# A change to a kernel

A Trainium2 kernel in Tile for eight cores. Each change is traced through the code before it is run; then its result is given, and at the end why.

## The inputs

From the reference program:

~~~python
D_MODEL = 1024
BATCH = 1
SEQ = 512
DEPTH = 2
HEAD_DIM = 64
N_HEADS = D_MODEL // HEAD_DIM
N_KV = 4
HPG = N_HEADS // N_KV
Q_WIDTH = N_HEADS * HEAD_DIM
KV_WIDTH = N_KV * HEAD_DIM
CMP_LEN = 32
CMP_STRIDE = 16
CMP_HIDDEN = 256
SLC_LEN = 64
N_SELECT = 16
NSA_WINDOW = 512
NSA_QBLK = 64
NSA_IN = Q_WIDTH + 6 * KV_WIDTH + 3 * N_HEADS
NSA_SPLITS = (Q_WIDTH, Q_WIDTH + KV_WIDTH, Q_WIDTH + 2 * KV_WIDTH, Q_WIDTH + 3 * KV_WIDTH,
              Q_WIDTH + 4 * KV_WIDTH, Q_WIDTH + 5 * KV_WIDTH, Q_WIDTH + 6 * KV_WIDTH)
SWA_WINDOW = 128
SWA_QBLK = 128
N_BUCKETS = 32
MAX_DISTANCE = 128
N_EXPERTS = 16
N_GROUPS = 4
EXPERTS_PER_GROUP = N_EXPERTS // N_GROUPS
TOP_K = 2
D_EXPERT = 256
N_A_LAYERS = max(1, DEPTH // 2)
N_B_LAYERS = DEPTH - N_A_LAYERS
ALPHA = (2.0 * DEPTH) ** 0.25
BETA = (8.0 * DEPTH) ** -0.25
LN_EPS = 1e-5
NEG = -1e30
ATTN_SCALE = HEAD_DIM ** -0.5
kernel_name = 'nsa_swa_sink_yoco_grouped_moe'
_drawn_inputs = setup_float32
def setup_float32(seed: int = 0) -> dict:
    key = jax.random.key(0)
    ks = jax.random.split(key, 24)
    D = D_MODEL
    nrm = lambda k, shape, s: jax.random.normal(k, shape, jnp.float32) * s
    return {
        'x': nrm(ks[0], (BATCH, SEQ, D), 1.0),
        'c': nrm(ks[1], (BATCH, D), 1.0),
        'nsa_w_in': nrm(ks[2], (N_A_LAYERS, D, NSA_IN), D ** -0.5),
        'cmp_k_w1': nrm(ks[3], (N_A_LAYERS, CMP_LEN * HEAD_DIM, CMP_HIDDEN), (CMP_LEN * HEAD_DIM) ** -0.5),
        'cmp_k_w2': nrm(ks[4], (N_A_LAYERS, CMP_HIDDEN, HEAD_DIM), CMP_HIDDEN ** -0.5),
        'cmp_v_w1': nrm(ks[5], (N_A_LAYERS, CMP_LEN * HEAD_DIM, CMP_HIDDEN), (CMP_LEN * HEAD_DIM) ** -0.5),
        'cmp_v_w2': nrm(ks[6], (N_A_LAYERS, CMP_HIDDEN, HEAD_DIM), CMP_HIDDEN ** -0.5),
        'cmp_k_pos': nrm(ks[7], (N_A_LAYERS, CMP_LEN, HEAD_DIM), 0.1),
        'cmp_v_pos': nrm(ks[8], (N_A_LAYERS, CMP_LEN, HEAD_DIM), 0.1),
        'nsa_w_out': nrm(ks[9], (N_A_LAYERS, Q_WIDTH, D), Q_WIDTH ** -0.5 * BETA),
        'swa_w_q': nrm(ks[10], (N_B_LAYERS, D, Q_WIDTH), D ** -0.5),
        'swa_sinks': nrm(ks[11], (N_B_LAYERS, N_HEADS), 0.5),
        'swa_w_out': nrm(ks[12], (N_B_LAYERS, Q_WIDTH, D), Q_WIDTH ** -0.5 * BETA),
        'shared_w_kv': nrm(ks[13], (D, 2 * KV_WIDTH), D ** -0.5),
        'rel_bias': nrm(ks[14], (N_BUCKETS, N_HEADS), 0.5),
        'router_w': nrm(ks[15], (D, N_EXPERTS), D ** -0.5),
        'router_b': nrm(ks[16], (N_EXPERTS,), 0.01),
        'moe_w_gate': nrm(ks[17], (DEPTH, N_EXPERTS, D, D_EXPERT), D ** -0.5),
        'moe_w_up': nrm(ks[18], (DEPTH, N_EXPERTS, D, D_EXPERT), D ** -0.5),
        'moe_w_down': nrm(ks[19], (DEPTH, N_EXPERTS, D_EXPERT, D), D_EXPERT ** -0.5 * BETA),
        'ada_w': nrm(ks[20], (DEPTH, D, 6 * D), 0.1 * D ** -0.5),
        'ada_b': nrm(ks[21], (DEPTH, 6 * D), 0.02),
        'ln_g': 1.0 + nrm(ks[22], (DEPTH, 2, D), 0.02),
        'ln_b': nrm(ks[23], (DEPTH, 2, D), 0.02),
    }
def setup_float32(seed=0):
    import zlib
    import numpy as np
    out = dict(_drawn_inputs(seed))
    spreads = {}
    factors = {'cmp_k_pos': 14.961, 'swa_sinks': 8.0}
    for name, (base, spread) in spreads.items():
        noise = np.random.default_rng([zlib.crc32(name.encode()), seed]).standard_normal(out[name].shape)
        drawn = base * np.exp(spread * noise) if base else spread * noise
        out[name] = __import__('jax').numpy.asarray(drawn.astype(out[name].dtype))
    for name, factor in factors.items():
        out[name] = (out[name] * factor).astype(out[name].dtype)
    return out
def setup_inputs():
    return {k: jnp.asarray(v).astype(jnp.bfloat16) for k, v in setup_float32(0).items()}
~~~

## The kernel

This version passes the check below. Parts that the changes do not touch are left out, as marked.

~~~python
import numpy as np
import ml_dtypes
import concourse.bass as bass
from concourse import mybir
BF = mybir.dt.bfloat16
F32 = mybir.dt.float32
ALU = mybir.AluOpType
ACT = mybir.ActivationFunctionType
AX = mybir.AxisListType
GROUPS = [list(range(8))]
ALPHA = 4.0 ** 0.25
LN_EPS = 1e-5
NEGV = -1e30
CORES = ("core_a", "core_b", "hbm")
def input_shard_spec():
    return {
        "c": (None, CORES),
        "ada_w": (None, CORES, None),
        "moe_w_gate": (None, CORES, None, None),
        "moe_w_up": (None, CORES, None, None),
        "moe_w_down": (None, CORES, None, None),
    }
def _bucket(d):
    d = np.asarray(d)
    df = np.maximum(d, 1).astype(np.float32)
    large = 16 + (np.log(df / np.float32(16)) / np.float32(np.log(128 / 16)) * np.float32(16)).astype(np.int32)
    large = np.minimum(large, 31)
    return np.where(d < 16, np.maximum(d, 0), large)
def _consts():
    bf = ml_dtypes.bfloat16
    eye = np.eye(128, dtype=np.float32)
    ident = np.concatenate([eye, eye[::-1]], axis=1).astype(bf)
    onehot = np.zeros((32, 512), np.float32)
    i = np.arange(512)
    onehot[_bucket(511 - i), i] = 1.0
    sel = np.zeros((16, 16, 128), np.float32)
    for e in range(16):
        sel[e, e, :] = 1.0
    mask1 = np.zeros((8, 192), np.float32)
    mask1[0, :128] = NEGV
    mask1[1, :64] = NEGV
    lower = np.zeros((4, 4, 4), np.float32)
    for a in range(4):
        for b in range(a):
            lower[:, a, b] = 1.0
    gw = np.array([4.0, 3.0, 2.0, 1.0], np.float32)
    small = np.concatenate([lower.reshape(1, 64), gw.reshape(1, 4)], axis=1)
    return {
        "ident": ident,
        "onehot": onehot.astype(bf),
        "sel": sel.reshape(16, 2048).astype(bf),
        "mask1": mask1.astype(bf),
        "small": small.astype(np.float32),
    }
def kernel(tc, ins, outs):
    _body(tc, ins, outs[0])
def _body(tc, ins, out, dbg=None):
    nc = tc.nc
    K = {k: nc.inline_tensor(v, name="k_" + k) for k, v in _consts().items()}
    pid = nc.partition_id()
    from contextlib import ExitStack
    with ExitStack() as es:
        W = es.enter_context(tc.sbuf_pool(name="w", bufs=1))
        S = es.enter_context(tc.sbuf_pool(name="s", bufs=1))
        T = es.enter_context(tc.sbuf_pool(name="t", bufs=2))
        PB = es.enter_context(tc.psum_pool(name="pb", bufs=4))
        PT_ = es.enter_context(tc.psum_pool(name="pt", bufs=3))
        PA = es.enter_context(tc.psum_pool(name="pa", bufs=1))
        DR = es.enter_context(tc.tile_pool(name="dr", bufs=1, space=bass.MemoryType.DRAM))
        def big(shape, dt=F32):
            return PB.tile(shape, dt, name="big", tag="big")
        def trp(shape, dt=BF):
            return PT_.tile(shape, dt, name="tr", tag="tr")
        sy = nc.sync
        ET = mybir.EngineType
        es.enter_context(tc.manual_schedule(engines={ET.SP, ET.PE, ET.Activation, ET.DVE}))
        sc_ = nc.scalar
        warm = S.tile([1, 1], F32, name="warm")
        nc.vector.memset(warm[:], 1.0)
        warm2 = S.tile([1, 1], F32, name="warm2")
        ident2 = S.tile([128, 256], BF, name="ident2")
        sc_.dma_start(out=ident2[:], in_=K["ident"][:, :])
        ident = ident2[:, 0:128]
        antij = ident2[:, 128:256]
        nc.scalar.activation(warm2[:], warm[:], ACT.Tanh)
        onehot = S.tile([32, 512], BF, name="onehot")
        sc_.dma_start(out=onehot[:], in_=K["onehot"][:, :])
        c_sb = S.tile([128, 1], BF, name="c_sb")
        sy.dma_start(out=c_sb[:], in_=ins["c"][:, :].rearrange("o p -> p o"), allow_slow_non_contiguous=True)
        ada_w = ins["ada_w"]
        ada0 = W.tile([128, 6144], BF, name="ada0", tag="ada")
        sy.dma_start(out=ada0[:, 0:2048], in_=ada_w[0, :, 0:2048])
        rb_w = S.tile([32, 18], BF, name="rb_w")
        sy.dma_start(out=rb_w[:, 0:16], in_=ins["rel_bias"][:, :])
        sy.dma_start(out=rb_w[:, 16:18], in_=ins["rel_bias"][:, bass.ds(pid * 2, 2)])
        x_sb = W.tile([128, 4, 1024], BF, name="x_sb", tag="x")
        xv = ins["x"][0, :, :].rearrange("(t p) d -> p t d", p=128)
        for t in range(2):
            sy.dma_start(out=x_sb[:, 2 * t:2 * t + 2, :], in_=xv[:, 2 * t:2 * t + 2, :])
        gid = pid // 2
        w_in = ins["nsa_w_in"]
        def wcols(start, n):
            return w_in[0, :, bass.ds(start, n)].rearrange("(k p) c -> p k c", p=128)
        w_q = W.tile([128, 8, 128], BF, name="w_q0")
        w_k = W.tile([128, 8, 2, 128], BF, name="w_k0")
        w_c = W.tile([128, 8, 128], BF, name="w_c0")
        w_v = W.tile([128, 8, 176], BF, name="w_v0")
        def kvcol(s):
            return 1024 + 256 * s + gid * 64
        ve = nc.vector
        qz = [S.tile([128, 512], BF, name=f"qz{h}") for h in range(2)]
        vp = S.tile([128, 4, 2, 192], BF, name="vp")
        vc = S.tile([64, 128], BF, name="vc")
        gk = S.tile([128, 2, 32], BF, name="gk")
        gv = S.tile([128, 2, 2, 32], BF, name="gv")
        vrow = S.tile([18, 1056], BF, name="vrow")
        ones = S.tile([128, 128], BF, name="ones")
        qd = S.tile([128, 8, 128], BF, name="qd")
        w1row = S.tile([16, 256], BF, name="w1row")
        ve.memset(vrow[:, 512:1056], NEGV)
        ve.memset(w1row[:], NEGV)
        ve.memset(qz[0][64:128, :], 0.0)
        ve.memset(qz[1][0:64, :], 0.0)
        ve.memset(vp[:, :, :, 0:64], 0.0)
        ve.memset(vp[:, :, :, 128:192], 0.0)
        cth = S.tile([128, 1], F32, name="cth")
        nc.scalar.activation(cth[:], c_sb[:], ACT.Tanh, scale=0.5)
        ct2 = S.tile([128, 1], F32, name="ct2")
        nc.vector.scalar_tensor_tensor(ct2[:], cth[:], 1.0, c_sb[:], ALU.add, ALU.mult)
        cond = S.tile([128, 1], BF, name="cond")
        nc.vector.tensor_scalar(cond[:], ct2[:], 0.5, None, ALU.mult)
        def ada_mm(ps, o, src, c0, c1):
            for ct in range(c0, c1):
                nc.tensor.matmul(ps[:, o + ct - c0:o + ct - c0 + 1], lhsT=src[:, ct * 128:(ct + 1) * 128],
                                 rhs=cond[:], start=True, stop=True, skip_group_check=True)
        def gather(*pairs, pat="R p f -> S p R f", how="repeat"):
            with tc.collective(replica_groups=GROUPS, shared_outs=[e for _, e in pairs], sems=len(pairs)) as cc:
                incs = [cc.remote_dma_broadcast_einops(e, m, remote_sem=cc.sems[i], **{how: pat}) for i, (m, e) in enumerate(pairs)]
                for i, (m, e) in enumerate(pairs):
                    cc.wait_inc(cc.sems[i], incs[i], acquire=[e])
        A2A = "R p S f -> S p R f"
        def keep_warm(n, acc=False):
            d = PA.tile([128, 512], F32, name="d", tag="acc") if acc else big([128, 512])
            for _ in range(n):
                nc.tensor.matmul(d[:], lhsT=ident, rhs=strip[0][:, 0:512], start=True, stop=True, skip_group_check=True)
        def table(func):
            nc.scalar.activation(warm2[:], warm[:], func)
        adps = PA.tile([128, 16], F32, name="adps", tag="acc")
        ada_mm(adps, 0, ada0, 0, 16)
        admA = S.tile([128, 16], F32, name="admA")
# ... lines 151 to 155 left out
        vdr = DR.tile([18, 1056], BF, name="vdr")
        w1dr = DR.tile([16, 256], BF, name="w1dr")
        par1 = S.tile([96, 128], BF, name="par1")
        sc_.dma_start(out=par1[:], in_=ins["ada_b"][:, :].rearrange("l (c p) -> (l c) p", p=128))
        sc_.dma_start(out=vdr[:], in_=vrow[:])
        adeA = S.tile([128, 8, 16], F32, name="adeA")
        dmz = DR.tile([1, 16], F32, name="dmz")
        sy.dma_start(out=dmz[:], in_=admA[0:1, :])
        gather((admA[:], adeA[:]))
        for kh in range(2):
            sy.dma_start(out=w_q[:, 4 * kh:4 * kh + 4, :], in_=wcols(pid * 128, 128)[:, 4 * kh:4 * kh + 4, :])
        sy.dma_start(out=w_k[:, :, 0, 0:64], in_=wcols(kvcol(2), 64))
        for b, s in ((0, 3), (1, 5)):
            sy.dma_start(out=w_v[:, :, b * 64:(b + 1) * 64], in_=wcols(kvcol(s), 64))
        sy.dma_start(out=w_v[:, :, 128:176], in_=w_in[0, :, 2560:2608].rearrange("(k p) c -> p k c", p=128))
        strip = [S.tile([128, 912], BF, name=f"strip{h}") for h in range(2)]
# ... lines 172 to 176 left out
        sy.dma_start(out=w_k[:, :, 1, 0:64], in_=wcols(kvcol(4), 64))
        w1 = W.tile([128, 32, 256], BF, name="w1", tag="w1")
        for b, nm in ((0, "cmp_k_w1"), (1, "cmp_v_w1")):
            sy.dma_start(out=w1[64 * b:64 * b + 64, :, :], in_=ins[nm][0, :, :].rearrange("(l d) h -> d l h", d=64))
        w2k = S.tile([128, 2, 128], BF, name="w2k")
        w2v = S.tile([128, 2, 64], BF, name="w2v")
        sy.dma_start(out=w2k[:, :, 0:64], in_=ins["cmp_k_w2"][0, :, :].rearrange("(m p) d -> p m d", p=128))
        sy.dma_start(out=w2v[:], in_=ins["cmp_v_w2"][0, :, :].rearrange("(m p) d -> p m d", p=128))
        sy.dma_start(out=ada0[:, 2048:6144], in_=ada_w[0, :, 2048:6144])
        xo_sb = S.tile([64, 1024], BF, name="xo_sb")
        sy.dma_start(out=xo_sb[:], in_=ins["x"][0, bass.ds(pid * 64, 64), :])
        wo = [W.tile([128, 8, 1024], BF, name="wo0", tag="wo")]
        wov = ins["nsa_w_out"][0, :, :].rearrange("(r p) n -> p r n", p=128)
        for h in range(4):
            sy.dma_start(out=wo[0][:, 2 * h:2 * h + 2, :], in_=wov[:, 2 * h:2 * h + 2, :])
        rw_b = S.tile([128, 8, 16], BF, name="rw_b")
        sy.dma_start(out=rw_b[:], in_=ins["router_w"][:, :].rearrange("(k p) e -> p k e", p=128))
        rbias_b = S.tile([64, 16], BF, name="rbias_b")
        sy.dma_start(out=rbias_b[:], in_=ins["router_b"][:].partition_broadcast(64))
        sel = S.tile([16, 256], BF, name="sel")
        sy.dma_start(out=sel[:], in_=K["sel"][:, bass.ds(pid * 256, 256)])
        small = S.tile([64, 68], F32, name="small")
        sy.dma_start(out=small[:], in_=K["small"][0, :].partition_broadcast(64))
        wg, wu, wd = {}, {}, {}
        def load_gu(l, e):
            wg[l, e] = W.tile([128, 8, 256], BF, name=f"wg{l}{e}", tag=f"wg{e}")
            wu[l, e] = W.tile([128, 8, 256], BF, name=f"wu{l}{e}", tag=f"wu{e}")
            sy.dma_start(out=wg[l, e][:], in_=ins["moe_w_gate"][l, e, :, :].rearrange("(k p) h -> p k h", p=128))
            sy.dma_start(out=wu[l, e][:], in_=ins["moe_w_up"][l, e, :, :].rearrange("(k p) h -> p k h", p=128))
        def load_d(l, es=(0, 1)):
            if l not in wd:
                wd[l] = W.tile([128, 2, 2, 1024], BF, name=f"wd{l}", tag="wd" if l == 0 else "ada")
            for e in es:
                sy.dma_start(out=wd[l][:, e], in_=ins["moe_w_down"][l, e, :, :].rearrange("(m p) n -> p m n", p=128))
        load_gu(0, 0)
        w_kv = W.tile([128, 8, 512], BF, name="w_kv", tag="x")
        ada1 = W.tile([128, 6144], BF, name="ada1", tag="ada")
        w_q1 = W.tile([128, 8, 1024], BF, name="w_q1", tag="w1")
        wq1v = ins["swa_w_q"][0, :, :].rearrange("(k p) c -> p k c", p=128)
        def load_wq1(h):
            sy.dma_start(out=w_q1[:, 2 * h:2 * h + 2, :], in_=wq1v[:, 2 * h:2 * h + 2, :])
        hT = W.tile([128, 8, 512], BF, name="hT", tag="hT")
# ... lines 219 to 226 left out
        parT = S.tile([128, 192], F32, name="parT")
# ... lines 228 to 232 left out
        adaT = S.tile([128, 96], F32, name="adaT")
        nc.vector.tensor_reduce(adaT[:, 0:16], adeA[:].rearrange("p r c -> p c r"), axis=AX.X, op=ALU.add)
        nc.vector.tensor_tensor(adaT[:, 0:16], adaT[:, 0:16], adab[:, 0:16], ALU.add)
        sc1 = S.tile([128, 8], F32, name="sc1")
# ... lines 237 to 244 left out
        par2 = S.tile([96, 128], BF, name="par2")
# ... lines 246 to 249 left out
        def proj(lhs_of_k):
            p = big([128, 512])
            for k in (0, 2, 1, 3, 4, 6, 5, 7):
                nc.tensor.matmul(p[:], lhsT=lhs_of_k(k), rhs=hT[:, k, :], start=(k == 0), stop=(k == 7))
            return p
# ... lines 255 to 263 left out
        kT = [S.tile([128, 512], BF, name=f"kT{b}") for b in range(2)]
        gth = S.tile([128, 4, 48], F32, name="gth")
        gsel = S.tile([128, 4, 3, 2], F32, name="gsel")
        def k_proj(b):
            pk = proj(lambda k: w_k[:, k, b, :])
            nc.scalar.copy(kT[b][:], pk[:])
        def v_proj(ts):
            for t in ts:
                pv = trp([128, 176], F32)
                for k in range(8):
                    nc.tensor.matmul(pv[:], lhsT=hT[:, k, t * 128:(t + 1) * 128], rhs=w_v[:, k, :], start=(k == 0), stop=(k == 7))
                nc.vector.tensor_copy(vp[:, t, :, 64:128], pv[:, 0:128].rearrange("p (b d) -> p b d", b=2))
                nc.scalar.activation(gth[:, t, :], pv[:, 128:176], ACT.Tanh, scale=0.5)
        def gates0():
            gview = gth[:].rearrange("p t (b h) -> p t b h", b=3)
            nc.vector.tensor_scalar(gsel[:], gview[:, :, :, bass.ds(pid * 2, 2)], 1.0, 0.5, ALU.add, ALU.mult)
        NK = [(qt + 1) * 128 for qt in range(4)]
        pe_, mx, sm, rs, ptT = {}, {}, {}, {}, {}
        po = PA.tile([128, 4, 128], F32, name="po", tag="acc")
        started = set()
        sps0 = {}
        def s_mm(qt, b):
            nk = NK[qt]
            per = 1 if nk > 256 else 2
            sps0[qt, b] = []
            for h0 in range(0, 2, per):
                sp = big([128, 512])
                sps0[qt, b].append(sp)
                for ii in range(per):
                    h = h0 + ii
                    o = sp[:, ii * nk:(ii + 1) * nk]
                    nc.tensor.matmul(o, lhsT=qz[h][:, qt * 128:(qt + 1) * 128], rhs=kT[b][:, 0:nk], start=True, stop=False, skip_group_check=True)
                    nc.tensor.matmul(o, lhsT=antij, rhs=strip[h][:, 384 - qt * 128:512], start=False, stop=True, skip_group_check=True)
        def s_sm(qt, b):
# ... lines 298 to 300 left out
            pe_[u] = T.tile([128, 2, 512], BF, name="pt", tag="pt", bufs=5)
            mx[u] = S.tile([128, 2], F32, name=f"mx{qt}{b}")
            sm[u] = S.tile([128, 2], F32, name=f"sm{qt}{b}")
# ... lines 304 to 309 left out
        def s_unit(qt, b):
            s_mm(qt, b)
            s_sm(qt, b)
        def n_unit(qt, b, pool=False):
            u = qt, b
            nk = NK[qt]
            rs[u] = S.tile([128, 2], F32, name=f"rs{qt}{b}")
            nc.vector.reciprocal(rs[u][:], sm[u][:])
            nc.vector.tensor_tensor(rs[u][:], rs[u][:], gsel[:, qt, 1 + b, :], ALU.mult)
            if pool:
                nc.gpsimd.tensor_tensor(pe_[u][:, :, 0:nk], pe_[u][:, :, 0:nk], rs[u][:].unsqueeze(2).to_broadcast([128, 2, nk]), ALU.mult)
                return
            for h in range(2):
                nc.vector.tensor_scalar(pe_[u][:, h, 0:nk], pe_[u][:, h, 0:nk], rs[u][:, h:h + 1], None, ALU.mult)
        def tp_unit(qts, b, eng):
# ... lines 325 to 331 left out
            t = T.tile([128, 8, 128], BF, name="ptT", tag="ptT", bufs=4)
            if eng == "a":
                nc.scalar.copy(t[:, 0:o], tp[:, 0:o])
            else:
                nc.vector.tensor_copy(t[:, 0:o], tp[:, 0:o])
# ... lines 337 to 340 left out
        def pv_unit(qt, b):
            for h in range(2):
                for kb in range(qt + 1):
                    lv = vp[:, kb, b, 64:192] if h == 0 else vp[:, kb, b, 0:128]
                    nc.tensor.matmul(po[:, qt, :], lhsT=lv, rhs=ptT[qt, b][:, h * (qt + 1) + kb, :], start=(qt not in started), stop=False, skip_group_check=True)
                    started.add(qt)
        pcm = []
        def c_part(j):
            if j == 0:
                pcm.extend(trp([128, 2, 32], F32) for _ in range(2))
            m, lh = j // 2, j % 2
            for l in range(16 * lh, 16 * lh + 16):
                for b in range(2):
                    nc.tensor.matmul(pcm[b][:, m, 0:31], lhsT=w1[64 * b:64 * b + 64, l, m * 128:(m + 1) * 128],
                                     rhs=kblk[64 * b:64 * b + 64, l, 0:31], start=(l == 0), stop=(l == 31),
                                     skip_group_check=True)
        nc.tensor.matmul(po[:].rearrange("p t q -> p (t q)"), lhsT=ident[64:128, :], rhs=qz[0][64:128, :], start=True, stop=False, skip_group_check=True)
        started.update(range(4))
        pq = proj(lambda k: w_q[:, k, :])
        nc.scalar.mul(qz[0][0:64, :], pq[0:64, :], 0.125)
        nc.vector.tensor_scalar(qz[1][64:128, :], pq[64:128, :], 0.125, None, ALU.mult)
        k_proj(0)
        v_proj((0, 1))
# ... lines 364 to 371 left out
        kblk = S.tile([128, 32, 32], BF, name="kblk")
        for lh in range(2):
            nc.vector.tensor_tensor(
                kblk[:, 16 * lh:16 * lh + 16, 0:31],
                pc[:, :].rearrange("p (n l) -> p l n", l=16)[:, :, lh:lh + 31],
                posT[:, 16 * lh:16 * lh + 16].unsqueeze(2).to_broadcast([128, 16, 31]), ALU.add)
        s_unit(1, 0)
        s_unit(0, 0)
# ... lines 380 to 390 left out
        sy.dma_start(out=w_kv[:], in_=ins["shared_w_kv"][:, :].rearrange("(k p) c -> p k c", p=128))
        load_wq1(0)
        pcx = [p[:, :, 0:31] for p in pcm]
        g1_ = S.tile([128, 2, 2, 31], F32, name="g1_")
# ... lines 395 to 408 left out
        kcmp = S.tile([128, 32], BF, name="kcmp")
# ... lines 410 to 424 left out
        for qt in range(4):
            for h in range(2):
                nc.tensor.matmul(psc[:, qt, h, :], lhsT=qz[h][:, qt * 128:(qt + 1) * 128], rhs=kcmp[:], start=True, stop=False, skip_group_check=True)
                x0 = 415 - qt * 128
                nc.tensor.matmul(psc[:, qt, h, :], lhsT=antij, rhs=strip[h][:, x0:x0 + 497:16], start=False, stop=True, skip_group_check=True)
# ... lines 430 to 432 left out
        mxc = S.tile([128, 8], F32, name="mxc")
        nc.vector.tensor_reduce(mxc[:], pscv, axis=AX.X, op=ALU.max)
        nc.vector.tensor_scalar(mxc[:], mxc[:], -1e29, None, ALU.max)
        pcs = S.tile([128, 8, 32], F32, name="pcs")
        nc.vector.tensor_tensor(pcs[:], pscv, mxc[:].unsqueeze(2).to_broadcast([128, 8, 32]), ALU.subtract)
        nc.scalar.activation(pcs[:], pcs[:], ACT.Exp)
        pv_unit(1, 0)
# ... lines 440 to 446 left out
        smc = S.tile([128, 8], F32, name="smc")
# ... lines 448 to 451 left out
        pcb = S.tile([128, 8, 32], BF, name="pcb")
        nc.vector.tensor_tensor(pcb[:], pcs[:], smc[:].unsqueeze(2).to_broadcast([128, 8, 32]), ALU.mult)
        tp_unit((1, 0), 1, "v")
        pv_unit(2, 1)
# ... lines 456 to 458 left out
        pct = S.tile([64, 4, 128], BF, name="pct")
        nc.scalar.copy(pct[:], ptc[:])
        pv_unit(1, 1)
        pv_unit(0, 1)
        keep_warm(1)
        nc.tensor.matmul(po[:].rearrange("p t q -> p (t q)"), lhsT=vc[:], rhs=pct[:].rearrange("p t q -> p (t q)"), start=False, stop=False, skip_group_check=True)
        osend = S.tile([128, 512], BF, name="osend", tag="osend")
        pof = po[:].rearrange("p t q -> p (t q)")
        nc.scalar.copy(osend[:], pof)
        adps2 = trp([128, 32], F32)
        ada_mm(adps2, 0, ada0, 16, 48)
        admB = S.tile([128, 32], F32, name="admB")
        nc.vector.tensor_copy(admB[:], adps2[:])
        adeB = S.tile([128, 8, 32], F32, name="adeB", tag="ade")
        orecv = S.tile([128, 8, 64], BF, name="orecv")
        lna = S.tile([128, 64], F32, name="lna")
        nc.vector.tensor_scalar(lna[:], parT[:, 96:160], ALPHA, None, ALU.mult)
        xr0 = S.tile([128, 8, 64], F32, name="xr0", tag="xa")
# ... lines 477 to 480 left out
        rwf = S.tile([128, 8, 16], F32, name="rwf")
        nc.vector.tensor_copy(rwf[:], rw_b[:])
        rbf = S.tile([64, 16], F32, name="rbf")
        nc.vector.tensor_copy(rbf[:], rbias_b[:])
        keep_warm(5)
        table(ACT.Abs_reciprocal_sqrt)
        with tc.collective(replica_groups=GROUPS, shared_outs=[orecv[:], adeB[:]], sems=2) as cc:
            i0 = cc.remote_dma_broadcast_einops(orecv[:], osend[:].rearrange("p (s f) -> p s f", s=8), remote_sem=cc.sems[0], rearrange=A2A)
            i1 = cc.remote_dma_broadcast_einops(adeB[:], admB[:], remote_sem=cc.sems[1], repeat="R p f -> S p R f")
            cc.wait_inc(cc.sems[0], i0, acquire=[orecv[:]])
            cc.wait_inc(cc.sems[1], i1, acquire=[adeB[:]])
        dmy = DR.tile([4, 64], BF, name="dmy")
        sy.dma_start(out=dmy[0:1, :], in_=orecv[0:1, 0, :])
        load_gu(0, 1)
        load_d(0, (0,))
        def acol(l, comp):
            return adaT[:, l * 48 + comp * 8:l * 48 + comp * 8 + 8]
        def col3(ap, n=8):
            return ap.unsqueeze(2).to_broadcast([128, n, 64])
        def mid3(ap, n=8):
            return ap.unsqueeze(1).to_broadcast([128, n, 64])
        gcol = {}
        gb = {}
        def fold(l, comp):
            g1 = S.tile([128, 8], F32, name=f"g1_{l}{comp}")
            nc.vector.tensor_scalar(g1[:], acol(l, comp), 1.0, None, ALU.add)
            gcol[l, comp] = g1
        def foldgb(l, s, lm, sh, sc):
            sc1_ = S.tile([128, 8], F32, name=f"sc1_{l}{s}")
            Gt = S.tile([128, 8], F32, name=f"G_{l}{s}")
            Bt = S.tile([128, 8], F32, name=f"B_{l}{s}")
            gb[l, s] = (Gt, Bt)
            o = (l * 2 + s) * 8
            nc.vector.tensor_scalar(sc1_[:], acol(lm, sc), 1.0, None, ALU.add)
            nc.vector.tensor_tensor(Gt[:], lng[:, o:o + 8], sc1_[:], ALU.mult)
            nc.vector.tensor_tensor(Bt[:], lnb[:, o:o + 8], sc1_[:], ALU.mult)
            nc.vector.tensor_tensor(Bt[:], Bt[:], acol(lm, sh), ALU.add)
        dg = {}
        def diag(key, G, tag):
            d = W.tile([128, 8, 128], BF, name=f"dg_{key}", tag=tag) if isinstance(tag, str) else tag
            d = d[:] if isinstance(tag, str) else d
            nc.gpsimd.tensor_tensor(d, ident.unsqueeze(1).to_broadcast([128, 8, 128]), G.unsqueeze(2).to_broadcast([128, 8, 128]), ALU.mult)
            dg[key] = d
        nc.vector.tensor_reduce(adaT[:, 16:24], adeB[:, :, 0:8].rearrange("p r c -> p c r"), axis=AX.X, op=ALU.add)
# ... lines 525 to 530 left out
        fold(0, 5)
        def scaled(hp, d, zz, nmu, cs=range(8)):
            for c in cs:
                nc.tensor.matmul(hp[:, c, :], lhsT=d[:, c, :], rhs=zz[:, 0, c, :], start=False, stop=False, skip_group_check=True)
        def centred(hp, d, nmu):
            for c in range(8):
                nc.tensor.matmul(hp[:, c, :], lhsT=d[:, c, :], rhs=nmu[:], start=False, stop=False, skip_group_check=True)
        def clear(hp):
            nc.tensor.matmul(hp[:].rearrange("p a t -> p (a t)"), lhsT=ident[64:128, :], rhs=qz[0][64:128, :], start=True, stop=False, skip_group_check=True)
        def ln_a(l, s, y, xr, groups, keys, pre=None):
            g1 = gcol[l, 2 if s == 0 else 5]
            z = S.tile([128, 8, 64], F32, name="z", tag="z")
            zz = S.tile([128, 2, 8, 64], BF, name="zz", tag="zz")
# ... lines 544 to 546 left out
            def stats(a, b):
                for c in range(a, b):
                    for i in range(2):
                        nc.tensor.matmul(st[i][:], lhsT=ones[:], rhs=zz[:, i, c, :], start=(c == 0), stop=(c == 7))
            for gi, (a, b) in enumerate(groups):
# ... lines 552 to 555 left out
                elif l == 0 and s == 0:
                    nc.scalar.copy(zz[:, 0, a:b], z[:, a:b])
                else:
                    nc.gpsimd.tensor_copy(zz[:, 0, a:b], z[:, a:b])
# ... lines 560 to 564 left out
            mu2 = T.tile([128, 64], F32, name="mu2", tag="mu2")
            nc.scalar.square(mu2[:], st[0][:])
            nmu = T.tile([128, 64], BF, name="nmu", tag="nmu")
# ... lines 568 to 575 left out
            var = T.tile([128, 64], F32, name="var", tag="var")
            nc.vector.scalar_tensor_tensor(var[:], st[1][:], LN_EPS, mu2[:], ALU.add, ALU.subtract)
            nc.vector.tensor_scalar(var[:], var[:], LN_EPS, None, ALU.max)
            rstd = T.tile([128, 64], F32, name="rstd", tag="rstd")
            nc.scalar.activation(rstd[:], var[:], ACT.Abs_reciprocal_sqrt)
            mu = T.tile([128, 64], F32, name="mu", tag="mu")
            nc.scalar.copy(mu[:], st[0][:])
            return z, mu, rstd, hps
        def norm_p(dst, hp, rstd, B, steps, after=None):
            h = S.tile([128, 8, 64], F32, name="hn", tag="h32")
            for op, eng, a, b in steps:
                if op == "m":
                    eng.tensor_tensor(h[:, a:b], hp[:, a:b], mid3(rstd[:], b - a), ALU.mult)
                else:
                    eng.tensor_tensor(dst[:, a:b], h[:, a:b], col3(B[:, a:b], b - a), ALU.add)
                    if after:
                        after(a, b)
        EARLY = (("m", nc.vector, 0, 2), ("m", nc.vector, 2, 4), ("a", nc.vector, 0, 2), ("a", nc.vector, 2, 4), ("m", nc.vector, 4, 8), ("a", nc.vector, 4, 8))
        BOTH = (("m", nc.vector, 0, 4), ("a", nc.gpsimd, 0, 4), ("m", nc.vector, 4, 8), ("a", nc.vector, 4, 8))
        def affine(dst, xn, G, B, eng):
            eng.tensor_tensor(dst[:], xn[:], col3(G), ALU.mult)
            eng.tensor_tensor(dst[:], dst[:], col3(B), ALU.add)
        def affine_b(dst, xn, G, B):
            for c in range(8):
                if c % 2 == 0:
                    nc.scalar.activation(dst[:, c, :], xn[:, c, :], ACT.Identity, bias=B[:, c:c + 1], scale=G[:, c:c + 1])
                else:
                    nc.vector.tensor_scalar(dst[:, c, :], xn[:, c, :], G[:, c:c + 1], B[:, c:c + 1], ALU.mult, ALU.add)
        def lncols(l, s):
            o = (l * 2 + s) * 8
            return lng[:, o:o + 8], lnb[:, o:o + 8]
        def lncols_a(l, s):
            o = (l * 2 + s) * 8
            return lna[:, o:o + 8], lna[:, 32 + o:32 + o + 8]
        def out_proj(l, oT):
            y = [trp([128, 4, 64], F32) for _ in range(2)]
            for dc in range(8):
                for r in range(8):
                    nc.tensor.matmul(y[dc // 4][:, dc % 4, :], lhsT=wo[l][:, r, dc * 128:(dc + 1) * 128], rhs=oT[:, r, :],
                                     start=(r == 0), stop=(r == 7), skip_group_check=True)
            return y
        def moe(l, y, xin, xr, keys, after_h=None, after_g=None, early=None, mid=None, end=None):
            hb = S.tile([128, 8, 64], BF, name="hb", tag="hb")
            hall = S.tile([128, 8, 8, 64], BF, name=f"hall{l}", tag="hall")
            z, mu, rstd, (hp,) = ln_a(l, 0, y, xin, [(0, 4), (4, 6), (6, 8)], [f"f{l}"])
            G, B = gb[l, 0]
            table(ACT.Exp)
            norm_p(hb, hp, rstd, B, EARLY)
            keep_warm(9)
            PCS = ((0, 2), (2, 4), (4, 8))
            gather(*[(hb[:, a:b, :].rearrange("p c t -> p (c t)"), hall[:, :, a:b, :].rearrange("p r c t -> p r (c t)")) for a, b in PCS])
            nc.vector.tensor_tensor(z[:], z[:], mid3(mu[:]), ALU.subtract)
            nc.vector.tensor_tensor(z[:], z[:], mid3(rstd[:]), ALU.mult)
            h32 = S.tile([128, 8, 64], F32, name="h32", tag="h32")
            nc.vector.tensor_tensor(h32[:], z[:], col3(G[:]), ALU.mult)
            nc.vector.tensor_tensor(h32[:], h32[:], col3(B[:]), ALU.add)
            xn = z
            def gu(pp, w, m, k):
                nc.tensor.matmul(pp[:], lhsT=w[:, k, m * 128:(m + 1) * 128], rhs=hall[:, :, k, :], start=(k == 0), stop=(k == 7))
            p0 = [[big([128, 512]) for _ in range(2)] for m in range(2)]
            def e0(pc, m, i):
                for k in range(*PCS[pc]):
                    gu(p0[m][i], (wg, wu)[i][l, 0], m, k)
# ... lines 639 to 641 left out
            lg = PA.tile([64, 16], F32, name="lg", tag="acc")
# ... lines 643 to 649 left out
            sg_ = T.tile([64, 16], F32, name="r_s", tag="r_s")
# ... lines 651 to 653 left out
            sb = T.tile([64, 16], F32, name="r_sb", tag="r_sb")
            nc.vector.tensor_tensor(sb[:], sg_[:], rbf[:], ALU.add)
            sb3 = sb[:].rearrange("p (g i) -> p g i", g=4)
            sj = sb3.unsqueeze(2).to_broadcast([64, 4, 4, 4])
            si = sb3.unsqueeze(3).to_broadcast([64, 4, 4, 4])
            gt = T.tile([64, 4, 4, 4], F32, name="r_gt", tag="r_gt")
            eq = T.tile([64, 4, 4, 4], F32, name="r_eq", tag="r_eq")
# ... lines 661 to 664 left out
            rk = T.tile([64, 4, 4], F32, name="r_rk", tag="r_rk")
            nc.vector.tensor_reduce(rk[:], gt[:], axis=AX.X, op=ALU.add)
            nc.vector.tensor_scalar(rk[:], rk[:], 1.5, None, ALU.is_lt)
            t4 = T.tile([64, 4, 4], F32, name="r_t4", tag="r_t4")
            nc.vector.tensor_tensor(t4[:], rk[:], sb3, ALU.mult)
            gs = T.tile([64, 4], F32, name="r_gs", tag="r_gs")
            nc.vector.tensor_reduce(gs[:], t4[:], axis=AX.X, op=ALU.add)
            gm = T.tile([64, 2], F32, name="r_gm", tag="r_gm")
# ... lines 673 to 675 left out
            nc.vector.tensor_scalar(gs[:], gs[:], gm[:, 1:2], None, ALU.is_equal)
            nc.vector.tensor_tensor(rk[:], rk[:], gs[:].unsqueeze(2).to_broadcast([64, 4, 4]), ALU.mult)
            nc.vector.tensor_tensor(t4[:], rk[:], sg_[:].rearrange("p (g i) -> p g i", g=4), ALU.mult)
            tot = T.tile([64, 1], F32, name="r_tot", tag="r_tot")
            nc.vector.tensor_reduce(tot[:], t4[:].rearrange("p g i -> p (g i)"), axis=AX.X, op=ALU.add)
            nc.vector.reciprocal(tot[:], tot[:])
            gte = T.tile([64, 16], BF, name="r_g", tag="r_g")
            nc.vector.tensor_scalar(gte[:], t4[:].rearrange("p g i -> p (g i)"), tot[:], 0.5, ALU.mult, ALU.mult)
            he = S.tile([128, 2, 2, 512], BF, name=f"he{l}", tag="he")
            gB = S.tile([128, 2, 512], BF, name=f"gB{l}", tag="gB")
            def act_(e, m, pg, pu):
                sgl = T.tile([128, 512], F32, name="sgl", tag="pt", bufs=5)
                nc.scalar.activation(sgl[:], pg[:], ACT.Tanh, scale=0.5)
                nc.vector.scalar_tensor_tensor(sgl[:], sgl[:], 1.0, pg[:], ALU.add, ALU.mult)
                if e:
                    nc.vector.tensor_tensor(sgl[:], sgl[:], gB[:, 1, :], ALU.mult)
                nc.vector.tensor_tensor(he[:, e, m, :], sgl[:], pu[:], ALU.mult)
            gall = S.tile([16, 8, 64], BF, name=f"gall{l}", tag="gall")
            for m in range(2):
                for i in range(2):
                    e0(2, m, i)
                    if (m, i) == (1, 0):
                        gtp = PA.tile([16, 64], BF, name="gtp", tag="acc")
                        nc.tensor.transpose(gtp[:], gte[:], ident[0:64, 0:64])
                        gT = T.tile([16, 64], BF, name="gT", tag="gT")
                        nc.vector.tensor_copy(gT[:], gtp[:])
                        gather((gT[:], gall[:]), *(early() if early else ()))
                        if after_g:
                            after_g(gall)
# ... lines 705 to 709 left out
            for m in range(2):
# ... lines 711 to 714 left out
                if m == 0:
                    for e in range(2):
                        gp = trp([128, 512], F32)
                        nc.tensor.matmul(gp[:], lhsT=sel[:, e * 128:(e + 1) * 128], rhs=gall[:].rearrange("p r t -> p (r t)"), start=True, stop=True)
                        nc.scalar.copy(gB[:, e, :], gp[:])
                    for m2 in range(2):
                        nc.vector.tensor_tensor(he[:, 0, m2, :], he[:, 0, m2, :], gB[:, 0, :], ALU.mult)
                act_(1, m, *pp)
            NP = 4
            y = [trp([128, 4, 64], F32) for _ in range(2)]
            rcv = [S.tile([128, 8, 2, 64], BF, name=f"rcv{l}{i}", tag=f"rcv{i}") for i in range(NP)]
            pds = {}
            def down(dc, js):
                if dc not in pds:
                    pds[dc] = trp([128, 512], F32) if dc == 2 else big([128, 512])
                for j in js:
                    nc.tensor.matmul(pds[dc][:], lhsT=wd[l][:, j // 2, j % 2, dc * 128:(dc + 1) * 128], rhs=he[:, j // 2, j % 2, :],
                                     start=(j == 0), stop=(j == 3))
            def ysum(p):
                for r in range(8):
                    nc.tensor.matmul(y[p // 2][:, 2 * (p % 2):2 * (p % 2) + 2, :], lhsT=ident, rhs=rcv[p][:, r], start=(r == 0), stop=(r == 7), skip_group_check=True)
# ... lines 736 to 738 left out
            with tc.collective(replica_groups=GROUPS, shared_outs=flat, sems=NP) as cc:
                inc = {}
                for p in range(NP):
                    snd = S.tile([128, 8, 2, 64], BF, name=f"snd{l}{p}", tag=f"snd{p}")
                    for dd in range(2):
                        dc = 2 * p + dd
                        if dc == 7:
                            for hh in range(2):
                                pd = big([128, 256])
                                for j in range(4):
                                    nc.tensor.matmul(pd[:], lhsT=wd[l][:, j // 2, j % 2, dc * 128:(dc + 1) * 128], rhs=he[:, j // 2, j % 2, 256 * hh:256 * hh + 256],
                                                     start=(j == 0), stop=(j == 3))
                                (nc.scalar.copy, nc.vector.tensor_copy)[hh](snd[:, 4 * hh:4 * hh + 4, dd, :], pd[:].rearrange("p (s t) -> p s t", s=4))
                            continue
                        down(dc, (3,) if dc < 3 else (0, 1, 2, 3))
                        pdv = pds[dc][:].rearrange("p (s t) -> p s t", s=8)
                        if dd == 0:
                            nc.scalar.copy(snd[:, :, dd, :], pdv)
                        else:
                            nc.vector.tensor_copy(snd[:, :, dd, :], pdv)
                    inc[p] = cc.remote_dma_broadcast_einops(flat[p], snd[:].rearrange("p s a t -> p s (a t)"), remote_sem=cc.sems[p], rearrange=A2A)
                    if p:
                        cc.wait_inc(cc.sems[p - 1], inc[p - 1], acquire=[flat[p - 1]])
                cc.wait_inc(cc.sems[NP - 1], inc[NP - 1], acquire=[flat[NP - 1]])
            table(ACT.Abs_reciprocal_sqrt)
            if end:
# ... lines 765 to 768 left out
            def pre(gi, stats, a, b):
                if gi == 1:
                    ysum(3)
                stats(a, b)
            return ln_a(l, 1, y, xr, [(0, 4), (4, 6), (6, 8)], keys, pre)
        y = out_proj(0, orecv)
        wo.append(W.tile([128, 8, 1024], BF, name="wo1", tag="wo"))
        wov1 = ins["swa_w_out"][0, :, :].rearrange("(r p) n -> p r n", p=128)
        b1 = S.tile([128, 8, 194], BF, name="b1")
        sink_b = S.tile([128, 8], BF, name="sink_b")
        mask1 = S.tile([128, 192], BF, name="mask1")
        def load_b1():
            wa = w1dr[:]
            for jr in range(2):
                sy.dma_start(out=b1[64 * jr:64 * jr + 64, :, 0:192],
                             in_=bass.AP(wa.tensor, wa.offset + (1 - jr) * 256, [[1, 64], [512, 8], [1, 192]]))
            for jj in range(2):
                sy.dma_start(
                    out=sink_b[64 * jj:64 * jj + 64, :],
                    in_=ins["swa_sinks"][0, :].rearrange("(t j) -> j t", j=2)[1 - jj].partition_broadcast(64),
                    allow_slow_non_contiguous=True)
            sy.dma_start(out=mask1[:], in_=K["mask1"][bass.ds(pid, 1), :].squeeze(0).partition_broadcast(128))
        def load_wo1(h):
            sy.dma_start(out=wo[1][:, 2 * h:2 * h + 2, :], in_=wov1[:, 2 * h:2 * h + 2, :])
        def after_h0(hall):
            sy.dma_start(out=dmy[1:2, :], in_=hall[0:1, 0, 4, :])
            for h in range(2):
                sy.dma_start(out=ada1[:, 3072 * h:3072 * h + 3072], in_=ada_w[1, :, 3072 * h:3072 * h + 3072])
            load_d(0, (1,))
        def after_g0(gall):
            sy.dma_start(out=dmy[1:2, 0:64], in_=gall[0:1, 0, :])
            load_b1()
            for h in range(1, 4):
                load_wq1(h)
            load_wo1(0)
            load_wo1(1)
        def after_moe0(rcv):
            kv_bufs()
        admC = S.tile([128, 48], F32, name="admC")
        adeC = S.tile([128, 8, 48], F32, name="adeC", tag="ade")
        def early0():
            adps3 = trp([128, 48], F32)
            ada_mm(adps3, 0, ada1, 0, 48)
            nc.vector.tensor_copy(admC[:], adps3[:])
            return ((admC[:], adeC[:]),)
        def mid0():
# ... lines 815 to 819 left out
            foldgb(1, 0, 1, 3, 4)
            nc.gpsimd.tensor_tensor(b1[:, :, 0:192], b1[:, :, 0:192], mask1[:].unsqueeze(1).to_broadcast([128, 8, 192]), ALU.add)
            nc.gpsimd.tensor_copy(b1[:, :, 192:193], sink_b[:].unsqueeze(2))
            dkq = W.tile([128, 2, 8, 128], BF, name="dkq", tag="hT")
            diag("k", lncols(0, 1)[0], dkq[:, 0])
            diag("q", gb[0, 1][0][:], dkq[:, 1])
            diag("f1", gb[1, 0][0][:], "dgA")
        xr1 = S.tile([128, 8, 64], F32, name="xr1", tag="xb")
        kvt = {}
        def kv_bufs():
            kvt["k"] = S.tile([128, 10, 128], BF, name="kall", tag="hall")
            kvt["v"] = S.tile([64, 10, 256], BF, name="vall", tag="he")
        z, mu, rstd, (hpk, hpq) = moe(0, y, xr0, xr1, ["k", "q"], after_h0, after_g0, early0, mid0, after_moe0)
        kall, vall = kvt["k"], kvt["v"]
        pk1 = PA.tile([128, 2, 64], F32, name="pk1", tag="acc")
# ... lines 835 to 838 left out
        x2b = S.tile([128, 8, 64], BF, name="x2b", tag="xb16")
        norm_p(x2b, hpk, rstd, lncols(0, 1)[1], BOTH)
        table(ACT.Exp)
        for gp in range(2):
# ... lines 843 to 846 left out
        hqb = S.tile([128, 8, 64], BF, name="hqb", tag="hb")
        norm_p(hqb, hpq, rstd, gb[0, 1][1], BOTH)
        nc.vector.tensor_tensor(z[:], z[:], mid3(mu[:]), ALU.subtract)
        ksend = S.tile([128, 128], BF, name="ksend")
        nc.scalar.copy(ksend[:], pk1[:].rearrange("p a t -> p (a t)"))
        vsend = S.tile([64, 256], BF, name="vsend")
        nc.scalar.copy(vsend[:], pv1[:])
        nc.vector.memset(kall[:, 0:2, :], 0.0)
        nc.vector.memset(vall[:, 0:2, :], 0.0)
        gather((ksend[:], kall[:, 2:10, :]), (vsend[:], vall[:, 2:10, :]))
        sy.dma_start(out=dmy[3:4, :], in_=vall[0:1, 2, 0:64])
        load_wo1(2)
# ... lines 859 to 861 left out
        xr2 = S.tile([128, 8, 64], F32, name="xr2", tag="xa")
# ... lines 863 to 868 left out
        kl = S.tile([128, 4, 3, 64], BF, name="kl")
        klv = kl[:].rearrange("p (a b) s t -> p b a s t", b=2)
        kav = kall[:].rearrange("p r (a t) -> p a r t", a=2)
        for gp in range(2):
            for u in range(2):
                nc.vector.tensor_copy(klv[64 * u:64 * u + 64, gp], kav[64 * gp:64 * gp + 64, :, bass.ds(pid, 3), :])
        nc.scalar.mul(qd[0:64, 4:8, 0:64], pqs[1][0:64], 0.125)
        nc.scalar.mul(qd[64:128, 4:8, 64:128], pqs[1][64:128], 0.125)
        vlA = S.tile([128, 256], BF, name="vlA")
        vlB = S.tile([64, 256], BF, name="vlB")
        nmx1 = S.tile([128, 8], F32, name="nmx1")
        sm1 = S.tile([128, 8], F32, name="sm1")
        p1 = W.tile([128, 8, 194], BF, name="p1", tag="hT")
        pT1_ = W.tile([128, 2, 8, 128], BF, name="pT1", tag="x")
        pTA = pT1_[:, 0]
        pTB = pT1_[0:64, 1]
        for ti in range(8):
            nc.tensor.matmul(sps[ti // 2][:, ti % 2, 0:192], lhsT=qd[:, ti, :], rhs=kl[:, ti // 2].rearrange("p s t -> p (s t)"), start=False, stop=True, skip_group_check=True)
        keep_warm(4, True)
        def mx1(half):
            t2 = slice(2 * half, 2 * half + 2)
            nc.vector.tensor_reduce(nmx1[:, t2], sps[half][:, :, 0:193], axis=AX.X, op=ALU.max, negate=True)
            for ii in range(2):
                ti = half * 2 + ii
                nc.scalar.activation(p1[:, ti, 0:193], sps[half][:, ii, 0:193], ACT.Exp, bias=nmx1[:, ti:ti + 1], accum_out=sm1[:, ti:ti + 1])
        tps = {}
        def nx(half):
            t2 = slice(2 * half, 2 * half + 2)
            nc.vector.reciprocal(sm1[:, t2], sm1[:, t2])
            pr = half // 2
            if half % 2 == 0:
                tps[pr] = trp([128, 4, 128]), trp([64, 4, 128])
            tis = 2 * half, 2 * half + 1
            for ti in tis:
                nc.vector.tensor_scalar(p1[:, ti, 0:192], p1[:, ti, 0:192], sm1[:, ti:ti + 1], None, ALU.mult)
            for ti in tis:
                nc.tensor.transpose(tps[pr][0][:, ti % 4, :], p1[:, ti, 0:128], ident)
            for ti in tis:
                nc.tensor.transpose(tps[pr][1][:, ti % 4, :], p1[:, ti, 128:192], ident)
        o1 = S.tile([128, 8, 64], BF, name="o1")
        def ev(pr):
            nc.vector.tensor_copy(pTA[:, 4 * pr:4 * pr + 4, :], tps[pr][0][:])
            nc.scalar.copy(pTB[:, 4 * pr:4 * pr + 4, :], tps[pr][1][:])
        def pv1_(c4):
            po = PA.tile([128, 4, 64], F32, name="po1", tag="acc")
            nc.tensor.matmul(po[:].rearrange("p a t -> p (a t)"), lhsT=ident[64:128, :], rhs=qz[0][64:128, 0:256], start=True, stop=False, skip_group_check=True)
            for v, pT in ((vlA, pTA), (vlB, pTB)):
                for u in range(2):
                    for cc_ in range(4):
                        ti = c4 * 4 + cc_
                        g = ti // 2
                        nc.tensor.matmul(po[64 * u:64 * u + 64, cc_, :], lhsT=v[:, g * 64:g * 64 + 64], rhs=pT[:, ti, 64 * u:64 * u + 64], start=False, stop=False, skip_group_check=True)
            if c4 == 0:
                nc.scalar.copy(o1[:, 0:4, :], po[:])
            else:
                nc.vector.tensor_copy(o1[:, 4:8, :], po[:])
        yo = [big([128, 4, 64]) for _ in range(2)]
        def oproj(c4):
            if c4 == 0:
                for t in yo:
                    nc.tensor.matmul(t[:].rearrange("p a t -> p (a t)"), lhsT=ident[64:128, :], rhs=qz[0][64:128, 0:256], start=True, stop=False, skip_group_check=True)
            for dc in range(8):
                for r in range(4 * c4, 4 * c4 + 4):
                    nc.tensor.matmul(yo[dc // 4][:, dc % 4, :], lhsT=wo[1][:, r, dc * 128:(dc + 1) * 128], rhs=o1[:, r, :], start=False, stop=False, skip_group_check=True)
        mx1(0)
        mx1(1)
        mx1(2)
        nc.gpsimd.tensor_copy(vlA[0:64, :], vall[:, bass.ds(pid, 1), :].rearrange("p o n -> p (o n)"))
        nc.gpsimd.tensor_copy(vlA[64:128, :], vall[:, bass.ds(pid + 1, 1), :].rearrange("p o n -> p (o n)"))
        nc.gpsimd.tensor_copy(vlB[:], vall[:, bass.ds(pid + 2, 1), :].rearrange("p o n -> p (o n)"))
        lnc = S.tile([128, 16], F32, name="lnc")
        for i, col in enumerate(lncols_a(0, 1)):
            nc.vector.tensor_copy(lnc[:, 8 * i:8 * i + 8], col)
        nc.gpsimd.tensor_tensor(xr2[:], z[:], col3(lnc[:, 0:8]), ALU.mult)
        nc.gpsimd.tensor_tensor(xr2[:], xr2[:], mid3(rstd[:]), ALU.mult)
        nc.gpsimd.tensor_tensor(xr2[:], xr2[:], col3(lnc[:, 8:16]), ALU.add)
        nx(0)
        keep_warm(2, True)
        mx1(3)
        nx(1)
        nx(2)
        ev(0)
        keep_warm(1, True)
        pv1_(0)
        nx(3)
        ev(1)
        table(ACT.Abs_reciprocal_sqrt)
        oproj(0)
        pv1_(1)
        oproj(1)
        y = yo
        xr3 = S.tile([128, 8, 64], F32, name="xr3", tag="xb")
        def after_h1(hall):
            sy.dma_start(out=dmy[1:2, :], in_=hall[0:1, 0, 4, :])
            load_d(1)
        diag("o", lncols(1, 1)[0], "hT")
        z, mu, rstd, (hp,) = moe(1, y, xr2, xr3, ["o"], after_h=after_h1)
        x4b = S.tile([128, 8, 64], BF, name="x4b", tag="xb16")
        osh = S.tile([64, 1024], BF, name="osh", tag="osend")
        oall = W.tile([64, 8, 1024], BF, name="oall", tag="w1")
        def out_part(a, b):
            po = trp([64, (b - a) * 128])
            for c in range(a, b):
                nc.tensor.transpose(po[:, (c - a) * 128:(c - a + 1) * 128], x4b[:, c, :], ident)
            if a == 4:
                nc.vector.tensor_copy(osh[:, a * 128:b * 128], po[:])
            else:
                nc.scalar.copy(osh[:, a * 128:b * 128], po[:])
        norm_p(x4b, hp, rstd, lncols(1, 1)[1], EARLY, out_part)
        gather(*[(osh[:, 512 * hh:512 * hh + 512], oall[:, :, 512 * hh:512 * hh + 512]) for hh in range(2)])
        for hh in range(2):
            (sy, sc_)[hh].dma_start(out=out[0, :, 512 * hh:512 * hh + 512].rearrange("(r t) d -> t r d", r=8), in_=oall[:, :, 512 * hh:512 * hh + 512])
~~~

## The check

Each version is built for the chip and then run in the instruction-level simulator with its race detector on. The run must end, and the outputs must be finite and agree with the reference within bounds. A version can fail by a data race, a semaphore race, a deadlock, NaN or inf, wrong values, a read of memory that it has not written, or a refusal by the build. The simulator fills memory that was never written with NaN and refuses most reads of bytes that still belong to an earlier tile. Tile gives a tile its slot at its first write; tiles of one tag take their slots in the order in which the code first writes them, while other ready work may be reordered; a deadlock over slots is found when the kernel is built.

## Change 1, to the kernel above

~~~diff
--- before.py
+++ after.py
@@ -2,6 +2,7 @@
 import ml_dtypes
 import concourse.bass as bass
 from concourse import mybir
+from concourse.libnrt import PhysicalAddress, get_dma_mask_from_physical, logical_to_physical_core_id
 BF = mybir.dt.bfloat16
 F32 = mybir.dt.float32
 ALU = mybir.AluOpType
@@ -964,17 +965,30 @@
         diag("o", lncols(1, 1)[0], "hT")
         z, mu, rstd, (hp,) = moe(1, y, xr2, xr3, ["o"], after_h=after_h1)
         x4b = S.tile([128, 8, 64], BF, name="x4b", tag="xb16")
-        osh = S.tile([64, 1024], BF, name="osh", tag="osend")
-        oall = W.tile([64, 8, 1024], BF, name="oall", tag="w1")
+        osh_ = S.tile([64, 4, 256], BF, name="osh", tag="osend")
+        osh = [osh_[:, q] for q in range(4)]
+        oall = W.tile([64, 4, 8, 256], BF, name="oall", tag="w1")
         def out_part(a, b):
             po = trp([64, (b - a) * 128])
             for c in range(a, b):
                 nc.tensor.transpose(po[:, (c - a) * 128:(c - a + 1) * 128], x4b[:, c, :], ident)
-            if a == 4:
-                nc.vector.tensor_copy(osh[:, a * 128:b * 128], po[:])
+            if b == 8:
+                nc.vector.tensor_copy(osh[a // 2], po[:])
             else:
-                nc.scalar.copy(osh[:, a * 128:b * 128], po[:])
-        norm_p(x4b, hp, rstd, lncols(1, 1)[1], EARLY, out_part)
-        gather(*[(osh[:, 512 * hh:512 * hh + 512], oall[:, :, 512 * hh:512 * hh + 512]) for hh in range(2)])
-        for hh in range(2):
-            (sy, sc_)[hh].dma_start(out=out[0, :, 512 * hh:512 * hh + 512].rearrange("(r t) d -> t r d", r=8), in_=oall[:, :, 512 * hh:512 * hh + 512])
+                nc.scalar.copy(osh[a // 2], po[:])
+        LAST = tuple((op, nc.vector, 2 * q, 2 * q + 2) for op, q in (("m", 0), ("m", 1), ("a", 0), ("m", 2), ("a", 1), ("m", 3), ("a", 2), ("a", 3)))
+        norm_p(x4b, hp, rstd, lncols(1, 1)[1], LAST, out_part)
+        with tc.collective(replica_groups=GROUPS, shared_outs=[oall[:, q] for q in range(4)], sems=4) as cc:
+            for arm in tc.SwitchCoreId([mybir.EngineType.Pool], n=512):
+                node = arm.node_id_4
+                r = arm.logical % 8
+                chip = [logical_to_physical_core_id(arm.logical - r + i, node, trn_type="TRN2") for i in range(8)]
+                masks = [get_dma_mask_from_physical(p, chip[0]) for p in chip]
+                dst = PhysicalAddress.from_phys(chip[0], node_id=node)
+                for q in range(4):
+                    cc.remote_dma(oall[:, q, r, :], osh[q], remote_sem=cc.sems[q], pid=dst.pnc, routing_id=dst.rid, dma_engine_mask=masks[r])
+                if r == 0:
+                    for q in range(4):
+                        cc.wait_inc(cc.sems[q], sum(bin(m).count("1") for m in masks), acquire=[oall[:, q]])
+        for q in range(4):
+            (sy, sc_)[q % 2].dma_start(out=out[0, :, 256 * q:256 * q + 256].rearrange("(r t) d -> t r d", r=8), in_=oall[:, q])
~~~

### Trace

1. The hunks in order.
   - Import: three physical-address helpers.
   - `osh`: `[64, 1024]` becomes `osh_` `[64, 4, 256]`, tag "osend", with four views.
   - `oall`: `[64, 8, 1024]` becomes `[64, 4, 8, 256]`, tag "w1".
   - `out_part`: the target is `osh[a // 2]`, and the vector copy is chosen by `b == 8`.
   - `LAST` replaces `EARLY` in the final `norm_p`.
   - `gather` becomes a hand-written `tc.collective` with four semaphores and a switch on Pool. Its sends all go to `chip[0]`, and its waits are only under `r == 0`.
   - The output goes in four DMAs instead of two, on sync and scalar alternately.

2. Sizes. `osh_` has 4*256 bf16, 2048 bytes per partition, as before. `oall` has 4*8*256 bf16, 16384 bytes, as before. The "w1" slot was last `w_q1`, 8*1024 bf16, also 16384 bytes. No space changes.

3. Does `LAST` compute every chunk of `h` before it is read? The order is m0, m1, a0, m2, a1, m3, a2, a3, all on `nc.vector`. Here m0 writes `h[:, 0:2]` before a0 reads it, m2 writes `h[:, 4:6]` before a2, and m3 writes `h[:, 6:8]` before a3. Each m has one PSUM input (`hp`) and one SBUF broadcast, so only one tensor operand is from PSUM. The DVE-to-DVE dependency through `h` is visible to Tile, which sets the semaphores. The arithmetic is complete over columns 0..7.

4. `out_part` by hand. After a0 it is called with (0, 2): `po` is `[64, 256]` bf16, 512 bytes in a 2 KiB bank. Two transposes of `x4b[:, 0, :]` and `x4b[:, 1, :]` fill columns 0:128 and 128:256, and ScalarE copies them to `osh[0]`. (2, 4) gives `osh[1]`, (4, 6) gives `osh[2]`, and (6, 8) gives `osh[3]` by VectorE. All four views are written, with matching `[64, 256]` shapes. A transpose without accumulation overwrites its columns. Unit-step, even-length bf16 runs that start on a 4-byte boundary land where addressed, as the Trainium skill says under PSUM.

5. Can four "tr" tiles on three slots lock? The old `EARLY` had three a steps, so three tiles; now there are four. The fourth takes a slot freed by an earlier copy. With the slots otherwise empty that is the copy of q0, queued on ScalarE long before, and waiting only for q0's transposes. PE order is q0, q1, q2, q3, and DVE issues a3 before the q3 copy. If `hp` from `ln_a` sits in a "tr" slot (its allocation is in the left-out lines), its last reader is m3, which precedes a2 and a3 on DVE. The third tile's transposes come after a2, hence after m3 anyway. No cycle appears.

6. `osh_` takes tag "osend", last `osend`, whose reader was the layer-0 collective. That is the same reuse as before. Its partial views are separate byte ranges 512 bytes apart, so a ScalarE write of q2 and a Pool send of q0 do not share bytes.

7. The send on core r. The source is `osh[q]` `[64, 256]`, the destination `oall[:, q, r, :]` `[64, 256]`. For r = 0 it lands in block 0 of core 0; for r = 3 in block 3 of core 0; for r = 7 in block 7 of core 0. `dst` is built once from `chip[0]`, so no send of any arm has cores 1..7 as target. Block r holds tokens 64r..64r+63, matching `x[0, bass.ds(pid * 64, 64), :]` and the output pattern `"(r t) d -> t r d"`. On core 0 the content is right.

8. Semaphore counts. Core r sends with `masks[r]`, made from `chip[r]` and `chip[0]`. Core 0 waits for the sum of popcounts over all eight masks on each `cc.sems[q]`. If each participating engine posts one increment, the sum equals the arrivals. Each q has its own semaphore and each sender contributes one DMA to it, so a partial arrival cannot stand in for a missing one. The Trainium skill does not say how a masked remote DMA counts; the use of the sum over the same masks is self-consistent.

9. May remote writes hit core 0's `oall` while `w_q1` is still in use there? `shared_outs` still names all four views, so the entry handshake is the collective's, as in the other uses. The printed body shows nothing that removes it.

10. What was removed: the old gather sent to every core ("S p R f") and did `cc.wait_inc(..., acquire=[e])` on every core. Now only core 0 receives and acquires. Do the reads also become core-0 only? The closing loop is:
    `for q in range(4): (sy, sc_)[q % 2].dma_start(out=out[0, :, 256 * q:...]..., in_=oall[:, q])`.
    It stands outside the `for arm` block and has no `pid` condition. It is issued on all eight cores.

11. Follow core 3. Its Pool arm has r = 3: four sends into core 0's `oall[:, q, 3, :]`, then `if r == 0` is false, so there is no wait and no acquire. Then its sync queue reads its own `oall[:, 0]`, 64 partitions by 4096 bytes, then q = 2; the scalar queue reads q = 1 and q = 3. Who wrote those bytes on core 3 under the name `oall`? Local instructions: none, since no memset or copy targets it. Remote senders: none by step 7. The last writer of that slot was `load_wq1`, for `w_q1`. The bytes therefore still belong to the earlier tile, and the same holds on cores 1, 2, 4, 5, 6 and 7.

12. Could that read be harmless? The data is finite weights, so it is not NaN. It would go to core 3's copy of `out`. A comparison that takes only core 0's output would not see the wrong values, and that seems to be the intention behind sending to `chip[0]` alone. But the stated simulator rule concerns the read itself: most reads of bytes still belonging to an earlier tile are refused. Whether naming the views in `shared_outs` counts as a write on the cores that receive nothing is not shown.

13. Other places. The output pattern `[64, 8, 256]` matches `oall[:, q]` `[64, 8, 256]`; the four column ranges 0:256, 256:512, 512:768 and 768:1024 cover D. On core 0 the four reads follow `wait_inc` with `acquire=[oall[:, q]]`, so the order holds there. All DMA operands are SBUF or DRAM.

14. Weighing. Core 0's path closes in steps 3 to 9. The remaining fault is on cores 1..7: an unconditional read of `oall` that nothing on those cores has written. It occurs on every schedule and comes before any comparison of outputs. If the read were tolerated, wrong values on seven cores would come next, and only a check confined to core 0 would pass. The forecast is a refused read of stale tile bytes, with real doubt left by the evidently deliberate core-0-only design.

Verdict before the run: it reads memory that it has not written, or goes out of bounds (chance of passing: 37 in 100).

### Result

The version read memory that it had not written, or went out of bounds.

~~~text
concourse.bass_interp.WorkerFailure: Worker process crashed during simulation: 5 (exit code 1), 6 (exit code 1)
Worker 5 raised RuntimeError: Attempt to read data for sbuf tensor oall_2308 (id: 254) accessed memory that's potentially conflicting with
- w_q1_245 (line 215, id: 49)
(The other workers' errors are in this exception's `raised`, and on stderr.)
~~~

## Trying a fix

Step 11 found this fault. Workers 5 and 6 crashed; the quoted error is worker 5's: its unguarded output DMA read `oall_2308` (id 254), whose bytes are still `w_q1_245`'s (id 49). Only core 0 receives, so only core 0 may read.

~~~diff
--- before.py
+++ after.py
@@ -991,4 +991,5 @@
                     for q in range(4):
                         cc.wait_inc(cc.sems[q], sum(bin(m).count("1") for m in masks), acquire=[oall[:, q]])
-        for q in range(4):
-            (sy, sc_)[q % 2].dma_start(out=out[0, :, 256 * q:256 * q + 256].rearrange("(r t) d -> t r d", r=8), in_=oall[:, q])
+        with tc.If(pid < 1):
+            for q in range(4):
+                (sy, sc_)[q % 2].dma_start(out=out[0, :, 256 * q:256 * q + 256].rearrange("(r t) d -> t r d", r=8), in_=oall[:, q])
~~~

Cores 1 to 7 skip the four reads, so the reported conflict cannot recur; core 0 still waits through `acquire=` for each quarter. The announced counts and the space are unchanged. Three risks remain: the comparison may want `out` from every core, the conditional may not build under the manual schedule, and the popcount sum may not be what the remote sends add. Together they leave the odds near even. Chance of passing: 50 in 100.

The patched version passed the check.

The pass confirms that the reads of `oall` on cores 1 to 7 were the fault, and that the conditional builds under the manual schedule with the popcount sum unchanged. The patch cures the fault: the reads now stand only where data arrives. It keeps the whole change, but `out` stays unwritten on seven cores; the pass shows that the check does not need it there. The patched version was not run on a chip.

## Why change 1 failed

The rule comes from the check's statement: most reads of bytes that still belong to an earlier tile are refused. A slot that changes hands needs a writer on each core that reads it, and `shared_outs` did not supply one on a core that receives nothing.

The wait does not supply one either. The closing reads come after the switch joins, where they wait for the largest count of any arm, and the join pads the other arms up to it. So the wait passes on a core where no byte has landed. Before the change, the gather pushed every block into every core, and `acquire=[e]` held each core's reads until they had landed.

On a chip those cores would read old finite weights without a fault, and core 0's data is unaffected: only the checker objects (not run).

The trace in hindsight. Steps 10 and 11 decided it. Step 12's doubt whether `shared_outs` "counts as a write on the cores that receive nothing" is settled by the refusal. Step 7's content on core 0 fits the later pass. Step 10 is right that only core 0 receives, but its "acquires" and step 11's "no wait and no acquire" hold only inside the arms: after the join every core's reads of `oall` wait for the padded count.

Step 8's "Core 0 waits for the sum" is loose: `cc.wait_inc` holds no engine itself; the count gates core 0's later reads and writes of `oall[:, q]`. Step 5 rested partly on left-out lines and said so. Step 9's entry handshake was a guess from the other uses; no run contradicts it.

Step 12's second thought, that a check may take only core 0's output, is borne out as likely: the patched version writes no `out` on cores 1 to 7 and passes. In that pass those cores no longer read its "finite weights" through `oall`.

To carry over. When an all-core gather becomes a send to one core, check that each tile read by code left unconditional still has a writer on every core, above all a tile that takes over another tile's slot.
